# A change to a kernel

A Trainium2 kernel in Tile. Each change is traced through the code before it is run; then its result is given, and at the end why.

## The inputs

From the reference program:

~~~python
D_MODEL = 2048
BATCH = 1
SEQ = 512
DEPTH = 1
DEC_BATCH = 8
DEC_SEQ = 16
PAST_LEN = 256
CHUNK = 64
MIX_WIDTH = D_MODEL
CONV_WIDTH = MIX_WIDTH // 2
CONV_KERNEL = 31
CONV_STATE = CONV_KERNEL - 1
HG_WIDTH = MIX_WIDTH - CONV_WIDTH
HG_HEAD_DIM = 128
HG_HEADS = HG_WIDTH // HG_HEAD_DIM
HG_BLOCK = CHUNK // 4
D_FF = ((8 * D_MODEL + 767) // 768) * 256
IN_COLS = 2 * CONV_WIDTH + 4 * HG_WIDTH
SPLITS = [CONV_WIDTH, 2 * CONV_WIDTH, 2 * CONV_WIDTH + HG_WIDTH,
          2 * CONV_WIDTH + 2 * HG_WIDTH, 2 * CONV_WIDTH + 3 * HG_WIDTH]
ALPHA = (2.0 * DEPTH) ** 0.25
BETA = (8.0 * DEPTH) ** -0.25
LN_EPS = 1e-5
kernel_name = "hymba_conformer_hgrn2_stream_step"
_first_inputs = setup_inputs
_narrow_inputs = setup_inputs
~~~

The reference program's inputs, by name, type and shape:

~~~text
x_prompt: float32 [1, 512, 2048]
x_sample: float32 [8, 16, 2048]
cache_conv: float32 [1, 8, 30, 1024]
state_hgrn: float32 [1, 8, 8, 128, 128]
w_in: float32 [1, 2048, 6144]
b_in: float32 [1, 6144]
w_dw: float32 [1, 31, 1024]
b_dw: float32 [1, 1024]
conv_norm_g: float32 [1, 1024]
conv_norm_b: float32 [1, 1024]
hg_lower_bounds: float32 [2, 1024]
hg_norm_g: float32 [1, 128]
w_out: float32 [1, 2048, 2048]
ln1_g: float32 [1, 2048]
ln1_b: float32 [1, 2048]
w_gate: float32 [1, 2048, 5632]
w_up: float32 [1, 2048, 5632]
w_down: float32 [1, 5632, 2048]
ln2_g: float32 [1, 2048]
ln2_b: float32 [1, 2048]
~~~

## The kernel

This version passes the check below. Parts that the changes do not touch are left out, as marked.

~~~python
from collections import deque
from contextlib import ExitStack
import numpy as np
import concourse.bass as bass
import concourse.tile as tile
from concourse import mybir
from concourse._compat import with_exitstack
F32 = mybir.dt.float32
F32R = mybir.dt.float32r
U8 = mybir.dt.uint8
AF = mybir.ActivationFunctionType
ALU = mybir.AluOpType
AX = mybir.AxisListType
PSUM = bass.MemoryType.PSUM
P = 128
D = 2048
KD = D // P
NTOK = 640
TH = NTOK // 2
SEQ = 512
NB = 8
LB = 16
CW = 1024
CT = CW // P
TAPS = 31
HIST = TAPS - 1
HEADS = 8
DFF = 5632
FT = DFF // P
QUADS = FT // 2
PAIRS_OUT = KD // 2
DOWN = (1, 2, 6, 7, 4, 5, 3)
EARLY = 20
ALPHA = 2.0 ** 0.25
EPS = 1e-5
DEFER = 4
NORM_AT = 6
PRODUCTS = ((1, 2), (6, 7), (5, 3), (4,))
STORED = ((4,), (6, 7), (5, 3))
BUDGET = 2.5
PER_TRANSFER = 84
SHARE = 0.8
SPARE = 1.8
MIXERS = "c0 c1 h0 c2 h1 c3 c4 h2 c5 h3 c6 c7 h4 h5 h6 h7".split()
LEVELS = (2, 4, 8, 16, 32, 64)
C_BIN = 0
C_WDW = C_BIN + 48
C_BDW = C_WDW + CT * TAPS
C_CNG = C_BDW + CT
C_CNB = C_CNG + CT
C_LB = C_CNB + CT
C_NG = C_LB + 2 * HEADS
C_L1G = C_NG + 1
C_L1B = C_L1G + KD
C_L2G = C_L1B + KD
C_L2B = C_L2G + KD
NPAR = C_L2B + KD
M_ID = 0
M_ONES = M_ID + P
M_PAIRS = M_ONES + P
M_STREAM = M_PAIRS + P
NCON = M_STREAM + NB
@with_exitstack
def kernel_body(ctx, tc, xT, cacheT, s_in, w_in, w_out, w_last, w_gate, w_up, w_down,
                               params, consts, masks, yT, conv_p, hg_p, conv_s, hg_s):
    nc = tc.nc
    vec, act, pool, pe = nc.vector, nc.scalar, nc.gpsimd, nc.tensor
    cp = ctx.enter_context(tc.tile_pool(name="cp", bufs=1))
    wp = ctx.enter_context(tc.tile_pool(name="wp", bufs=3))
    xp = ctx.enter_context(tc.tile_pool(name="xp", bufs=1))
    tp = ctx.enter_context(tc.tile_pool(name="tp", bufs=4))
    sp = ctx.enter_context(tc.tile_pool(name="sp", bufs=2))
    dp = ctx.enter_context(tc.tile_pool(name="dp", bufs=1, space=bass.MemoryType.DRAM))
    pg = ctx.enter_context(tc.tile_pool(name="pg", bufs=2, space=PSUM))
    ph = ctx.enter_context(tc.tile_pool(name="ph", bufs=2, space=PSUM))
    def psg():
        return pg.tile([P, 2, 512], F32, tag="g", name="psg")
    def psd():
        return ph.tile([P, 2, 512], F32, tag="h", name="psd")
    def psh():
        return ph.tile([P, 1024], F32, tag="h", name="psh")
    def tmp(shape=(P, NTOK)):
        return tp.tile(list(shape), F32, tag="tmp", name="tmp")
    ctx.enter_context(tc.manual_schedule(engines={mybir.EngineType.PE, mybir.EngineType.DVE, mybir.EngineType.Activation}))
    mixer = ExitStack()
    hp = mixer.enter_context(tc.tile_pool(name="hp", bufs=1))
    par = cp.tile([P, NPAR], F32, name="par")
    con = cp.tile([P, NCON], F32, name="con")
    msk = cp.tile([P, len(LEVELS), P // 2], U8, name="msk")
    def col(i):
        return par[:, i:i + 1]
    ident = con[:, M_ID:M_ID + P]
    ones = con[:, M_ONES:M_ONES + P]
    pairs = con[:, M_PAIRS:M_PAIRS + P]
    smask = con[:, M_STREAM:M_STREAM + NB]
    eps = cp.tile([P, 1], F32, name="eps")
    vec.memset(eps, EPS)
    warm = cp.tile([P, 1], F32, name="warm")
    def load_constants():
        nc.sync.dma_start(par, params)
        nc.sync.dma_start(con, consts)
        mraw = hp.tile([P, len(LEVELS), P // 2], F32, tag="s0", name="mraw")
        nc.sync.dma_start(mraw, masks)
        pool.tensor_copy(msk, mraw)
    lanes = []
    fillers = deque()
    credit = [0.0]
    def tick(budget=BUDGET):
        credit[0] = min(credit[0], 0.0) + budget
        for g in list(lanes):
            try:
                credit[0] -= next(g)
            except StopIteration:
                lanes.remove(g)
        for g in list(fillers):
            while credit[0] > 0:
                try:
                    cost = next(g)
                except StopIteration:
                    fillers.remove(g)
                    break
                if cost is None:
                    break
                credit[0] -= cost
    def fill():
        try:
            return next(fillers[0])
        except StopIteration:
            fillers.popleft()
            return 0.0
    def finish(g):
        for _ in g:
            pass
    def part(src, hi, lo, lows=None):
        act.copy(hi, src)
        low = lambda: vec.tensor_tensor(lo, src, hi.bitcast(F32), op=ALU.subtract)
        lows.append(low) if lows is not None else low()
    def columns(w, n=4):
        hi, lo = w
        return [(hi[:, P * q:P * (q + 1)], lo[:, P * q:P * (q + 1)]) for q in range(n)]
    feed = deque()
    sources = deque()
    ready = deque()
    lows = deque()
    rings = deque([wp] * 3)
    def take(ahead=None):
        if ahead is None:
            ahead = len(rings) - 1
        while (feed or sources) and len(ready) <= ahead:
            if not sources:
                sources.append(feed.popleft()())
            src = sources.popleft()
            n = src.shape[-1]
            hi, lo = (rings[0].tile([P, 512], F32R, tag=tag, name=tag, bufs=3 if rings[0] is wp else 1)[:, :n]
                      for tag in ("hi", "lo"))
# ... lines 156 to 163 left out
    def settle():
        while lows:
            lows.popleft()()
    def feed_weights(*srcs, offset=2500):
        raws = []
        def width(src):
            return src.shape[-1] * (src.shape[1] if len(src.shape) == 3 else 1)
        def raw():
            if not raws:
                with tc.high_priority(offset=offset):
                    t = wp.tile([P, 1024], F32, tag="raw", name="raw")
# ... lines 175 to 187 left out
    def split(kt, half, src, lows=None):
        t = xp.tile([P, 2, TH], F32R, tag=f"x{kt}_{half}", name="x")
        part(src, t[:, 0], t[:, 1], lows)
        return t[:, 0], t[:, 1]
    background = deque()
    since = [0]
    def mac(out, w, x, start, stop):
        since[0] += 3 * len(x)
        if since[0] >= PER_TRANSFER and background:
            since[0] = 0
            background.popleft()()
        for ps, (xh, xl) in zip(out, x):
            pe.matmul(ps, w[0], xh, start=start, stop=False)
            pe.matmul(ps, w[0], xl, start=False, stop=False)
        for ps, (xh, xl) in zip(out, x):
            pe.matmul(ps, w[1], xh, start=False, stop=stop)
    def gemm(xs, out, done, each=None):
        for u in range(4):
            ws = take()
            for q in range(4):
                kt = 4 * u + q
                mac(out, ws[q], xs[kt], kt == 0, kt == KD - 1)
            tick()
            settle()
            if u == 3:
                credit[0] -= done() or 0.0
            if each:
                each(u)
    xs = {}
    def load_x(kt):
        t = tmp()
        with tc.high_priority(offset=5000):
            nc.sync.dma_start(t, xT[:, kt])
        xs[kt] = [split(kt, h, t[:, TH * h:TH * (h + 1)]) for h in range(2)]
    def first_pair(outs):
        load_x(0)
        for u in range(4):
            ws = []
            for i, out in enumerate(outs):
                ws.append(take(0 if u == 0 else 1 if u < 3 else None))
                if u == 0 and i == 0:
                    continue
                for kt in range(4 * u, 4 * u + 4):
                    if kt + 1 < KD and kt + 1 not in xs:
                        load_x(kt + 1)
                    for j in range(2) if u == 0 else (i,):
                        mac(outs[j], ws[j][kt % 4], xs[kt], kt == 0, kt == KD - 1)
            if u == 1:
                load_constants()
# ... lines 237 to 239 left out
    lbt = cp.tile([P, 5 * HEADS], F32, name="lbt")
    lm, e0, e1, lb, oml = (lbt[:, HEADS * i:HEADS * (i + 1)] for i in range(5))
    def lower_bounds():
        l0, l1 = par[:, C_LB:C_LB + HEADS], par[:, C_LB + HEADS:C_LB + 2 * HEADS]
        vec.tensor_tensor(lm, l0, l1, op=ALU.max)
        vec.tensor_tensor(e0, l0, lm, op=ALU.subtract)
        vec.tensor_tensor(e1, l1, lm, op=ALU.subtract)
        act.activation(e0, e0, AF.Exp)
        act.activation(e1, e1, AF.Exp)
        vec.tensor_tensor(e1, e0, e1, op=ALU.add)
        vec.reciprocal(e1, e1)
        vec.tensor_tensor(lb, e0, e1, op=ALU.mult)
        vec.tensor_scalar(oml, lb, -1.0, 1.0, op0=ALU.mult, op1=ALU.add)
    def log_rsqrt(dst, v):
        act.activation(dst, v, AF.Ln)
        yield 0.0
        act.activation(dst, dst, AF.Exp, scale=-0.5)
    def newton(dst, v, scr):
        vec.tensor_tensor(scr, dst, dst, op=ALU.mult)
        vec.scalar_tensor_tensor(scr, scr, -0.5, v, op0=ALU.mult, op1=ALU.mult)
        vec.scalar_tensor_tensor(dst, scr, 1.5, dst, op0=ALU.add, op1=ALU.mult)
    def both(ps):
        return ps[:, :, :TH]
    def by_half(t):
        return t.rearrange("p (h n) -> p h n", h=2)
    HALF = QUADS * P
    s_d = {i: [dp.tile([P, HALF], F32, name=f"s{i}_{p}") for p in range(PAIRS_OUT)] for i in (5, 7, 6, 3)}
    def quarter_of(p, r, c):
        return w_down[2 * p + r, :, HALF * c:HALF * (c + 1)]
    def weight_sums():
        for terms in (lambda p: [(5, quarter_of(p, 1, 0), quarter_of(p, 1, 1)),
                                 (7, quarter_of(p, 0, 0), quarter_of(p, 1, 0))],
                      lambda p: [(6, s_d[5][p], quarter_of(p, 0, 0))],
                      lambda p: [(3, s_d[6][p], quarter_of(p, 0, 1))]):
            for p in range(PAIRS_OUT):
                for i, *two in terms(p):
                    for j in range(2):
                        out, x, y = (t[:, HALF // 2 * j:HALF // 2 * (j + 1)] for t in (s_d[i][p], *two))
                        background.append(lambda out=out, x=x, y=y: (act.dma_start(out, x),
                                                                     pool.dma_start(out, y, accum_op=ALU.add)))
    mixed = {}
    def new_mixed(i):
        if i % 2 == 0:
            mixed[i // 2, "pair"] = xp.tile([P, 2, NTOK], F32, tag=f"mx{i // 2}", name="mx")
        mixed[i] = mixed[i // 2, "pair"][:, i % 2]
        return mixed[i]
    def conv_tile(c):
        pb = psg()
        pa = psh().rearrange("p (h n) -> p h n", h=2) if c == 0 else psg()
        cv = new_mixed(c)
        u = hp.tile([P, HIST + SEQ], F32, tag="u", name="u", bufs=2)
        us = hp.tile([P, NB, HIST + LB], F32, tag="us", name="us", bufs=2)
        pool.memset(u[:, :HIST], 0.0)
        hist = tmp((P, NB, HIST))
        pool.dma_start(hist, cacheT[c])
        pool.tensor_copy(us[:, :, :HIST], hist)
        def streams(ap):
            return ap.rearrange("p (b l) -> p b l", b=NB)
        def gate():
            act.activation(by_half(cv), both(pb), AF.Sigmoid, bias=col(C_BIN + CT + c))
        def glu():
            for out, a, g in ((u[:, HIST:HIST + TH], pa[:, 0, :TH], cv[:, :TH]),
                              (u[:, HIST + TH:], pa[:, 1, :SEQ - TH], cv[:, TH:SEQ]),
                              (us[:, :, HIST:], streams(pa[:, 1, SEQ - TH:TH]), streams(cv[:, SEQ:]))):
                vec.scalar_tensor_tensor(out, a, col(C_BIN + c), g, op0=ALU.add, op1=ALU.mult)
            st = tmp((P, HIST * (NB + 1)))
            pool.tensor_copy(st[:, :HIST], u[:, SEQ:])
            pool.tensor_copy(streams(st[:, HIST:]), us[:, :, LB:])
            pool.dma_start(conv_p[c], st[:, :HIST])
            pool.dma_start(conv_s[c], st[:, HIST:])
            fillers.append(conv_taps(c, u, us))
            return 1.0
        oa, ob = [pa[:, 0, :TH], pa[:, 1, :TH]], [pb[:, 0, :TH], pb[:, 1, :TH]]
        if c == 0:
            first_pair([oa, ob])
            gate()
            glu()
        else:
            gemm(xs, ob, gate)
            gemm(xs, oa, glu)
    taps_done = [0]
    def conv_taps(c, u, us):
        cv = mixed[c]
        yp, ys = cv[:, :SEQ], cv[:, SEQ:].rearrange("p (b l) -> p b l", b=NB)
        w0 = C_WDW + c * TAPS
        for j in range(TAPS):
            for y, x in ((yp, u[:, j:j + SEQ]), (ys, us[:, :, j:j + LB])):
                if j == 0:
                    vec.tensor_scalar(y, x, col(w0), col(C_BDW + c), op0=ALU.mult, op1=ALU.add)
                else:
                    vec.scalar_tensor_tensor(y, x, col(w0 + j), y, op0=ALU.mult, op1=ALU.add)
            yield 0.93
        conv_sum(c)
        taps_done[0] += 1
        yield 0.7
    csum = sp.tile([P, NTOK], F32, tag="sums", name="csum")
    def conv_sum(c):
        if c == 1:
            vec.tensor_tensor(csum, mixed[0], mixed[1], op=ALU.add)
        elif c > 1:
            vec.tensor_tensor(csum, csum, mixed[c], op=ALU.add)
    def mean_of(t, out, n):
        for i in range(0, n, TH):
            j = i // TH
            pe.matmul(out[:, 512 * j:512 * j + TH], ones, t[:, i:i + TH], start=True, stop=True)
    def conv_norm():
        yield 0.0
        mean = psh()
        mean_of(csum, mean, NTOK)
        mv, *spare = [sp.tile([P, NTOK], F32, tag=tag, name="cn") for tag in ("xr", "xr", "sums")]
        act.activation(by_half(mv), by_half_ps(mean), AF.Copy, scale=float(D // CW))
        yield 0.0
        for c in range(CT + 2):
            if c < CT:
                vec.tensor_tensor(mixed[c], mixed[c], mv, op=ALU.subtract)
            if c == 2:
                vec.tensor_copy(csum, spare[0])
            elif c > 2:
                vec.tensor_tensor(csum, csum, spare[c % 2], op=ALU.add)
            if 0 < c <= CT:
                act.activation(spare[(c - 1) % 2], mixed[c - 1], AF.Square)
            yield 1.4
        var = psh()
        mean_of(csum, var, NTOK)
        rs, (v, sc) = csum, spare
        act.activation(by_half(v), by_half_ps(var), AF.Identity, bias=eps, scale=float(D // CW))
        yield from log_rsqrt(rs, v)
        yield 0.0
        newton(rs, v, sc)
        yield 2.2
        for c in range(CT + 2):
            if c < CT:
                vec.tensor_tensor(mixed[c], mixed[c], rs, op=ALU.mult)
            if c > 1:
                vec.tensor_tensor(mixed[c - 2], mixed[c - 2], spare[c % 2], op=ALU.mult)
            if 0 < c <= CT:
                for func, out in ((AF.Sigmoid, spare[(c - 1) % 2]), (AF.Identity, mixed[c - 1])):
                    act.activation(out, mixed[c - 1], func, bias=col(C_CNB + c - 1), scale=col(C_CNG + c - 1))
            yield 1.4
    def by_half_ps(ps):
        return ps.rearrange("p (h n) -> p h n", h=2)[:, :, :TH]
    qm = hp.tile([P, NB, P], F32, name="qm")
    pool.memset(qm, 0.0)
    def silu_from(ps, dst, bias):
        sg = tmp()
        act.activation(by_half(sg), both(ps), AF.Sigmoid, bias=bias)
        vec.scalar_tensor_tensor(by_half(dst), both(ps), bias, by_half(sg), op0=ALU.add, op1=ALU.mult)
    def wide(tag):
        return sp.tile([P, NTOK], F32, tag=tag, name=tag, bufs=1)
    def blk(t, c):
        return t[:, P * c:P * (c + 1)]
    def chunks(t, n):
        return t[:, :P * n].rearrange("p (c t) -> p c t", t=P)
    def transposed(src, dst=None):
        ps = psh()
        for c in range(5):
            pe.transpose(blk(ps, c), blk(src, c), ident)
        if dst is not None:
            act.copy(dst, ps[:, :NTOK])
        return ps
    def head(h, each=None):
        nt = 2 * CT + h
        f, k, q, late = wide("a0"), wide("a1"), wide("a2"), {}
        def out():
            ps = psg()
            return ps, [ps[:, 0, :TH], ps[:, 1, :TH]]
        def forget():
            sf = tmp()
            act.activation(by_half(sf), both(pf), AF.Sigmoid, bias=col(C_BIN + nt + HEADS))
            vec.tensor_scalar(f, sf, oml[:, h:h + 1], lb[:, h:h + 1], op0=ALU.mult, op1=ALU.add)
            vec.tensor_scalar(k, f, -1.0, 1.0, op0=ALU.mult, op1=ALU.add)
            return 0.8
        def query():
            silu_from(pq, q, col(C_BIN + nt))
            lanes.append(recurrence(h, f, k, q, late))
            return 0.8
        def value():
            late["v"] = wide("a4")
            act.activation(by_half(late["v"]), both(pi), AF.Identity, bias=col(C_BIN + nt + 2 * HEADS))
        def output_gate():
            late["g"] = wide("a7")
            silu_from(pgt, late["g"], col(C_BIN + nt + 3 * HEADS))
            return 0.8
        pf, o = out()
        gemm(xs, o, forget)
        pq, o = out()
        gemm(xs, o, query)
        pi, o = out()
        gemm(xs, o, value)
        pgt, o = out()
        gemm(xs, o, output_gate, each)
    def recurrence(h, f, k, q, late):
        s0 = hp.tile([P, NB, P], F32, tag="s0", name="s0")
        pool.dma_start(s0, s_in[:, h].rearrange("b k v -> k b v"))
        a = wide("a3")
        def upper(t, c, m):
            return blk(t, c).rearrange("p (b two m) -> p b two m", two=2, m=m)[:, :, 1]
        ps = psh()
        for c in range(5):
            even = blk(q, c).rearrange("p (b two) -> p b two", two=2)[:, :, 0]
            pe.matmul(blk(ps, c)[:, :P // 2], blk(k, c), even, start=True, stop=True)
        fv, kv, qv = (t.rearrange("p (b two) -> p b two", two=2) for t in (f, k, q))
        vec.tensor_tensor(kv[:, :, 0:1], kv[:, :, 0:1], fv[:, :, 1:2], op=ALU.mult)
        yield -0.5
        for c in range(5):
            odd = blk(q, c).rearrange("p (b two) -> p b two", two=2)[:, :, 1]
            pe.matmul(blk(ps, c)[:, P // 2:], blk(k, c), odd, start=True, stop=True)
        by_pair = a.rearrange("p (c b two) -> p c two b", two=2, b=P // 2)
        for two in range(2):
            vec.tensor_tensor(by_pair[:, :, two], chunks(ps, 5)[:, :, P // 2 * two:P // 2 * (two + 1)],
                              pairs[:, P // 2 * two:P // 2 * (two + 1)].unsqueeze(1).to_broadcast([P, 5, P // 2]),
                              op=ALU.mult)
        tt = hp.tile([P, NTOK], F32, tag="tt", name="tt")
        t = tt[:, :NTOK // 2]
        vec.tensor_tensor(t.unsqueeze(2), fv[:, :, 0:1], fv[:, :, 1:2], op=ALU.mult)
        vec.tensor_tensor(qv[:, :, 0:1], qv[:, :, 0:1], fv[:, :, 0:1], op=ALU.mult)
        vec.tensor_tensor(qv[:, :, 1:2], qv[:, :, 1:2], t.unsqueeze(2), op=ALU.mult)
        off = NTOK // 2
        yield 0.9
        vt, kt = wide("a6"), wide("a5")
        for i, m in enumerate(LEVELS):
            if m == 16:
                transposed(late["v"], vt)
            nblk = 5 if m < LB else 4
            n = P * nblk
            ps = psh()
            for c in range(nblk):
                pe.matmul(ps[:, P // 2 * c:P // 2 * (c + 1)], blk(k, c), upper(q, c, m), start=True, stop=True)
            by_block = {"m": m, "b": P // (2 * m)}
            vec.copy_predicated(
                a[:, :n].rearrange("p (c b two m) -> p c b two m", two=2, **by_block)[:, :, :, 1],
                msk[:, i].rearrange("p (b m) -> p b m", m=m).unsqueeze(1).to_broadcast([P, nblk, P // (2 * m), m]),
                ps[:, :n // 2].rearrange("p (c b m) -> p c b m", **by_block))
            nb = n // (2 * m)
            tv = t[:, :2 * nb].rearrange("p (b two) -> p b two", two=2)
            kv = k[:, :n].rearrange("p (b two m) -> p b two m", two=2, m=m)[:, :, 0]
            qv = q[:, :n].rearrange("p (b two m) -> p b two m", two=2, m=m)[:, :, 1]
            vec.tensor_tensor(kv, kv, tv[:, :, 1:2].to_broadcast([P, nb, m]), op=ALU.mult)
            vec.tensor_tensor(qv, qv, tv[:, :, 0:1].to_broadcast([P, nb, m]), op=ALU.mult)
            t2 = tt[:, off:off + nb]
            off += nb
            vec.tensor_tensor(t2.unsqueeze(2), tv[:, :, 0:1], tv[:, :, 1:2], op=ALU.mult)
            if m == 8:
                t16 = t2
                pool.tensor_copy(stream_blocks(qm), q[:, SEQ:].rearrange("p (b l) -> p b l", b=NB))
            t = t2
            yield 0.3
        t128 = t
        vms = []
        for g in range(2):
            vm = tmp((P, 4, P))
            vec.tensor_tensor(vm, blk(vt, 4).unsqueeze(1).to_broadcast([P, 4, P]),
                               smask[:, 4 * g:4 * g + 4].unsqueeze(2).to_broadcast([P, 4, P]), op=ALU.mult)
            vms.append(vm)
        transposed(k, kt)
        yield -0.5
        pk, pks = psh(), psh()
        for c in range(4):
            pe.matmul(blk(pk, c), blk(kt, c), blk(vt, c), start=True, stop=True)
        st = hp.tile([P, 4, P], F32, tag="st", name="st")
        vec.tensor_copy(st[:, 0], blk(pk, 0))
        for c in range(1, 4):
            vec.scalar_tensor_tensor(st[:, c], st[:, c - 1], t128[:, c:c + 1], blk(pk, c),
                                     op0=ALU.mult, op1=ALU.add)
        pool.dma_start(hg_p[h], st[:, 3])
        for g in range(2):
            pe.matmul(pks[:, 512 * g:512 * (g + 1)], blk(kt, 4), vms[g], start=True, stop=True)
        yield -1.4
        po = psh()
        for c in range(5):
            pe.matmul(blk(po, c), blk(a, c), blk(vt, c), start=True, stop=c == 0)
            if 0 < c < 4:
                pe.matmul(blk(po, c), blk(q, c), st[:, c - 1], start=False, stop=True)
        for b in range(NB):
            pe.matmul(blk(po, 4), qm[:, b], s0[:, b], start=False, stop=b == NB - 1)
        for b in range(NB):
            vec.scalar_tensor_tensor(s0[:, b], s0[:, b], t16[:, 32 + b:33 + b], blk(pks, b),
                                     op0=ALU.mult, op1=ALU.add)
        pool.dma_start(hg_s[:, h].rearrange("b k v -> k b v"), s0)
        sq = tmp()
        act.activation(sq, po[:, :NTOK], AF.Square)
        yield -1.5
        sm = hp.tile([P, 3, 5], F32, tag="sm", name="sm", bufs=2)
        ms, rs, sc = sm[:, 0], sm[:, 1], sm[:, 2]
        vec.tensor_reduce(ms, chunks(sq, 5), AX.X, ALU.add)
        vec.tensor_scalar(ms, ms, 1.0 / P, EPS, op0=ALU.mult, op1=ALU.add)
        act.activation(rs, ms, AF.Sqrt)
        yield 0.8
        vec.reciprocal(rs, rs)
        newton(rs, ms, sc)
        on = tmp()
        vec.tensor_tensor(chunks(on, 5), chunks(po, 5), rs.unsqueeze(2).to_broadcast([P, 5, P]), op=ALU.mult)
        yield 1.2
        pt = transposed(on)
        mx = new_mixed(CT + h)
        vec.scalar_tensor_tensor(mx, pt[:, :NTOK], col(C_NG), late["g"], op0=ALU.mult, op1=ALU.mult)
        yield 0.3
    def stream_blocks(t):
        base = t[:, 0, :LB]
        return bass.AP(base.tensor, base.offset, [list(base.ap[0]), [P + LB, NB], [1, LB]])
    ms = {kt: [None, None] for kt in range(KD)}
    def split_mixed(kt, h):
        ms[kt][h] = split(kt, h, mixed[kt][:, TH * h:TH * (h + 1)])
    def split_early(u):
        for kt in range(4 * u, min(4 * u + 4, KD - 1)):
            split_mixed(kt, 0)
        if u == 0:
            raw = wp.tile([P, 1024], F32, tag="raw", name="raw")
            nc.sync.dma_start(raw[:, :DEFER * P], w_last)
            last_w.extend(hp.tile([P, HIST + SEQ], F32R, tag="u", name="wl", bufs=2) for _ in range(2))
            part(raw[:, :DEFER * P], *(t[:, :DEFER * P] for t in last_w))
    last_w = []
    def split_second():
        for kt in range(KD - 1):
            split_mixed(kt, 1)
            yield 0.8
    for u in range(4):
        feed_weights(*(w_in[n][:, u // 2, 512 * (u % 2):512 * (u % 2 + 1)] for n in (0, CT)), offset=5000)
    for job in MIXERS[1:]:
        i = int(job[1])
        tiles = (CT + i, i) if job[0] == "c" else [2 * CT + HEADS * g + i for g in (1, 0, 2, 3)]
        for n in tiles:
            for u in range(2):
                feed_weights(w_in[n][:, u])
    for h in range(2):
        for n in range(KD):
            for u in range(2):
                feed_weights(w_out[n][:, u, :1024 - P * (u == 1 and h == 0 and n < DEFER)])
    products = [((w_gate, w_up)[i % 2][i // 2], i < EARLY) for i in range(2 * QUADS)]
    for wq, _ in products[:EARLY]:
        for s in range(2):
            feed_weights(wq[s, 0, :, :512], wq[s, 1, :, :512])
    conv_tile(0)
    weight_sums()
    for job in MIXERS[1:]:
        i = int(job[1])
        if job[0] == "h":
            if i == NORM_AT:
                while fillers:
                    fill()
                lanes.append(conv_norm())
            head(i, split_early if i == HEADS - 1 else None)
            continue
        while taps_done[0] < i - 1:
            fill()
        conv_tile(i)
    fillers.append(split_second())
    res = {}
    hs = {kt: [None, None] for kt in range(KD)}
    def half(t, h):
        return t[:, TH * h:TH * (h + 1)]
    def res_pair(p, h):
        return res[p][:, :, TH * h:TH * (h + 1)]
    def pair_tmp():
        return tmp((P, 2, TH))
    def accumulate(sums, t, first):
        if first:
            vec.tensor_copy(sums, t)
        else:
            vec.tensor_tensor(sums, sums, t, op=ALU.add)
    def project(h, sums):
        pend = []
        if h == 0:
            wl = columns(last_w, DEFER)
        for p in range(KD // 2):
            ps = psg()
            xr = sp.tile([P, 2, TH], F32, tag="xr", name="xr")
            pool.dma_start(xr, xT[:, 2 * p:2 * p + 2, TH * h:TH * (h + 1)])
            wait = h == 0 and 2 * p < DEFER
            for j in range(2):
                kt = 0
                while kt < KD - wait:
                    for w in take():
                        mac([ps[:, j, :TH]], w, [ms[kt][h]], kt == 0, kt == KD - 1)
                        kt += 1
                    if kt in (8, KD - wait):
                        tick(SPARE)
                    settle()
            pend.append((p, ps, xr))
            if wait and 2 * p + 2 < DEFER:
                continue
            if wait:
                while lanes:
                    tick(SPARE)
                split_mixed(KD - 1, 0)
                split_mixed(KD - 1, 1)
                for p2, ps2, _ in pend:
                    for j in range(2):
                        mac([ps2[:, j, :TH]], wl[2 * p2 + j], [ms[KD - 1][h]], False, True)
                while fillers:
                    fill()
            for p2, ps2, xr2 in pend:
                if h == 0:
                    res[p2] = xp.tile([P, 2, NTOK], F32, tag=f"mx{p2}", name="res")
# ... lines 634 to 637 left out
    def mean_pair(sums, out):
        for j in range(2):
            pe.matmul(out, ones, sums[:, j], start=j == 0, stop=j == 1)
    def across(t):
        return t.unsqueeze(1).to_broadcast([P, 2, TH])
    h_d = [dp.tile([P, 2, NTOK], F32, name=f"h_d{p}") for p in range(KD // 2)]
    PAIRS = [0, 4, 1, 5, 2, 6, 3, 7]
    def norm1(h, sums):
# ... lines 646 to 672 left out
        def run(n=4):
            n = min(n, len(lows))
            for _ in range(n):
                lows.popleft()()
            return 0.45 * n
        def affine(p):
            r = res_pair(p, h)
            for j in range(2):
                n = 2 * p + j
                act.activation(r[:, j], r[:, j], AF.Identity, bias=col(C_L1B + n), scale=col(C_L1G + n))
                if h == 0 or n >= KD // 2:
                    hs[n][h] = split(n, h, r[:, j], lows)
            if h == 1:
                pool.dma_start(h_d[p], res[p])
        if h == 0:
# ... lines 688 to 694 left out
            affine(p)
        else:
            for i in range(0, KD // 2, 2):
                for p in PAIRS[i:i + 2]:
# ... lines 699 to 715 left out
    def pair_sums():
        return sp.tile([P, 2, TH], F32, tag="sums", name="sums")
# ... lines 718 to 722 left out
    gp = ctx.enter_context(tc.tile_pool(name="gp", bufs=5))
    rings.append(gp)
    KH = KD // 2
    b11, b21 = [hs[k][0] for k in range(KH)], [hs[KH + k][0] for k in range(KH)]
    t1, t2, t3, t4 = [], [], [], []
    def combine(k):
        lower, upper = res[k // 2][:, k % 2], res[k // 2 + KH // 2][:, k % 2]
        h11, h12, h21, h22 = half(lower, 0), half(lower, 1), half(upper, 0), half(upper, 1)
        ta, tb = pair_tmp(), pair_tmp()
        vec.tensor_tensor(ta[:, 0], h12, h11, op=ALU.subtract)
        vec.tensor_tensor(ta[:, 1], h22, ta[:, 0], op=ALU.subtract)
        vec.tensor_tensor(tb[:, 0], h22, h12, op=ALU.subtract)
        vec.tensor_tensor(tb[:, 1], ta[:, 1], h21, op=ALU.subtract)
        return ta, tb
    def combined(k, ta, tb, lows):
        m = xp.tile([P, 2, 2, TH], F32R, tag=f"mx{k // 2 + KH // 2 * (k % 2)}", name="t12")
        part(ta, m[:, 0], m[:, 1], lows)
        t1.append((m[:, 0, 0], m[:, 1, 0]))
        t2.append((m[:, 0, 1], m[:, 1, 1]))
        m = sp.tile([P, 2, TH], F32R, tag=f"a{k}", name="t3", bufs=1)
        part(tb[:, 0], m[:, 0], m[:, 1], lows)
        t3.append((m[:, 0], m[:, 1]))
        t4.append(split(k, 1, tb[:, 1], lows))
    later = deque()
    def follow(budget=SHARE):
        spent = 0.0
        while later and spent < budget:
            cost, f = later.popleft()
            f()
            spent += cost
        return spent
    between = deque()
    def product(out, x, s):
        while between and (cost := next(between[0], None)) != SHARE:
            if cost is None:
                between.popleft()
        for q, c in enumerate(take()):
            k = 4 * s + q
            mac([out], c, [x[k]], k == 0, k == KH - 1)
        settle()
        follow()
    def early(store):
        ps = psg()
# ... lines 766 to 771 left out
        def first():
            act.copy(t[:, 0], ps[:, 0, :TH])
        def second():
            vec.tensor_tensor(t[:, 1], t[:, 0], ps[:, 1, :TH], op=ALU.add)
            pool.dma_start(store, t)
        later.extend([(SHARE, first), (0.4, second)])
        tick()
    def feed_quad(wq, stored):
        for s in range(2):
            a, mixes = {}, {}
            def mix(x, y, op):
                t = gp.tile([P, 512], F32, tag="S", name="S")
                vec.tensor_tensor(t, x, y, op=op)
                return t
            def raw(name, s=s, a=a):
                if not a:
                    with tc.high_priority(offset=2500):
                        for i in range(2):
                            t = wp.tile([P, 1024], F32, tag="raw", name="raw")
                            nc.sync.dma_start(t, wq[s, i])
                            a[f"1{i + 1}"], a[f"2{i + 1}"] = t[:, :512], t[:, 512:]
                return a[name]
            def s1(name, mixes=mixes, raw=raw):
                mixes[1] = mix(raw("21"), raw("22"), ALU.add)
                return raw(name)
            def s2(mixes=mixes, raw=raw):
                mixes[2] = mix(mixes[1], raw("11"), ALU.subtract)
                return mixes[2]
            forms = {
# ... lines 801 to 805 left out
                3: lambda raw=raw, mixes=mixes: mix(raw("12"), mixes[2], ALU.subtract),
                4: (lambda s1=s1: s1("22")) if stored else lambda raw=raw: raw("22"),
            }
            for i in sum(STORED if stored else PRODUCTS, ()):
                feed.append(forms[i])
    banks = [psg, psd]
    def quad(stored, c11, c12, c21, c22, upper, lower):
        groups = PRODUCTS if stored is None else STORED
        bank = {}
        for group in groups:
# ... lines 816 to 821 left out
        def add(out, x, i, op=ALU.add):
            return 0.4, lambda: vec.tensor_tensor(out, x, bank[i], op=op)
        sums = {
            2: [(0.0, lambda: act.copy(p1, bank[1])), add(c11, p1, 2)],
            7: [add(u[:, 1], p1, 6), add(u2[:, 0], u[:, 1], 7)],
            3: [add(c22, u2[:, 0], 5), add(u2[:, 1], u[:, 1], 5), add(c12, u2[:, 1], 3), (0.7, upper)],
        }
        sums.setdefault(4 if stored is None else 7, []).append(add(c21, u2[:, 0], 4, ALU.subtract))
        if stored is not None:
            pool.dma_start(p1, stored[:, 0])
# ... lines 832 to 840 left out
    act_d = [dp.tile([P, 2, NTOK], F32, name=f"act_d{j}") for j in range(QUADS)]
    t1_d = [dp.tile([P, 2, TH], F32, name=f"t1_d{jj}") for jj in range(QUADS // 2)]
    t2_d = [dp.tile([P, 2, TH], F32, name=f"t2_d{jj}") for jj in range(QUADS // 2)]
    def swiglu(j):
        stored = early_d[2 * j:2 * j + 2] if 2 * j < EARLY else [None, None]
        g = [sp.tile([P, NTOK], F32, tag="xr", name="gu") for _ in range(2)]
        def silu(e):
            sg = tmp()
            act.activation(sg, g[e], AF.Sigmoid)
            later.append((0.7, lambda: vec.tensor_tensor(g[e], g[e], sg, op=ALU.mult)))
        quad(stored[0], half(g[0], 0), half(g[0], 1), half(g[1], 0), half(g[1], 1),
             lambda: silu(0), lambda: silu(1))
        v = [tmp() for _ in range(2)]
        def store(e):
            vec.tensor_tensor(g[e], g[e], v[e], op=ALU.mult)
            pool.dma_start(act_d[j][:, e], g[e])
# ... lines 857 to 868 left out
    def space(n):
        kind, k = spaces[n % len(spaces)]
        if kind == "a":
            return sp.tile([P, 2, TH], F32R, tag=f"a{k}", name="b", bufs=1)
        return xp.tile([P, 2, TH], F32R, tag=f"x{k}_{int(kind == 'y')}", name="b")
    def loads(i, jj):
        parts = {1: ("11",), 2: ("21",), "t1": ("12", "11"), 6: ("22", "t1"), 7: ("22", "12"), 4: ("t2", "21"),
                 5: ("t1",), 3: ("22",)}[i]
        if i == 1:
            tags = ["pre", "pre", "a4", "a5", "a6", "a7", "pre", "pre", "tmp", "tmp", "pre"][jj:jj + 1]
        elif i == "t1":
            tags = ["pre", "pre"]
        elif i == 3:
            tags = ["pre", "a4", "pre", "a5"][jj % 4:jj % 4 + 1]
        elif len(parts) == 1:
            tags = [("tmp", "pre")[jj % 4 < 2]]
        else:
            tags = [("pre", "pre"), ("tmp", "tmp"), ("tmp", "tmp")][jj % 3]
        out = []
        for tag, name in zip(tags, parts):
            if tag == "pre":
                t = gp.tile([P, 2, TH], F32, tag="pre", name="pre", bufs=2)
            elif tag == "xr":
                t = sp.tile([P, 2, TH], F32, tag="xr", name="pre2")
            elif tag[0] == "a":
                t = sp.tile([P, 2, TH], F32, tag=tag, name="pre1", bufs=1)
            else:
                t = pair_tmp()
            if name in ("t1", "t2"):
                src = (t1_d, t2_d)[name == "t2"][jj]
            else:
                src = half3(act_d[jj + QUADS // 2 * (int(name[0]) - 1)], int(name[1]) - 1)
            with tc.high_priority(offset=2500 if i == 1 else 0):
                pool.dma_start(t, src)
            out.append(t)
        return out
    def half3(t, h):
        return t[:, :, TH * h:TH * (h + 1)]
# ... lines 907 to 931 left out
    def first_sums(jj):
        got = loads("t1", jj)
        yield 0.0
        for _ in range(6):
            yield SHARE
        vec.tensor_tensor(got[0], got[0], got[1], op=ALU.subtract)
        yield 0.85
        pool.dma_start(t1_d[jj], got[0])
    def begin():
        if not fillers:
            fillers.append(prepare(DOWN[0]))
        fill()
    def down_weights(i, p, j, n):
        w = {1: lambda: quarter_of(p, 0, 0), 2: lambda: quarter_of(p, 0, 1), 4: lambda: quarter_of(p, 1, 1)}
        return (w[i]() if i in w else s_d[i][p])[:, P * j:P * (j + n)]
    def runs(i):
        if i == DOWN[0]:
            return [(range(q, q + 4), [(j, min(4, QUADS - j)) for j in range(0, QUADS, 4)]) for q in (0, 4)]
        return [((p,), [(j, min(8, QUADS - j)) for j in range(0, QUADS, 8)]) for p in range(PAIRS_OUT)]
    def feed_down(i):
        for group, turns in runs(i):
            for j, n in turns:
                step = 2 if n == 4 else 1
                for p in group[::step]:
                    feed_weights(*(down_weights(i, p + e, j, n) for e in range(step)))
    acts = []
    early_d = []
    after = []
# ... lines 960 to 963 left out
    for i in range(EARLY):
        early_d.append(dp.tile([P, 2, TH], F32, name=f"early{i}"))
# ... lines 966 to 972 left out
    def quarter(p, r, h):
        return res[p][:, r, TH * h:TH * (h + 1)]
    def down(i, done, between=None):
# ... lines 976 to 982 left out
        for group, turns in runs(i):
# ... lines 984 to 989 left out
            for j0, n in turns:
                for p in group:
                    progress[1] = p
                    if i == DOWN[0] and j0 == 4 * (1 + p % 4):
                        res[p] = xp.tile([P, 2, NTOK], F32, tag=f"mx{p}", name="res")
                        act.dma_start(res[p], h_d[p])
                    j = j0
                    while j < j0 + n:
# ... lines 998 to 1005 left out
                        if between is not None and p == PAIRS_OUT - 1:
                            between.popleft()() if between else None
                    if j == QUADS:
                        for q in ([p] if len(group) == 1 else [p - 1, p] if p % 2 else []):
                            later.extend(done(q, bank[q]))
    def bank_pair():
        banks.reverse()
        return banks[0]()[:, :, :TH]
    def one_bank():
        return bank_pair()[:, 0]
    def add(out, x, i=ALU.add, cost=0.5):
        return cost, lambda: vec.tensor_tensor(out, out, x, op=i)
    def twice(x):
        return x.unsqueeze(1).to_broadcast([P, 2, TH])
    def lower(p):
        return res[p][:, 1].rearrange("p (h t) -> p h t", h=2)
    def done1(p, x):
        two = res[p].rearrange("p r (h t) -> p r h t", h=2)
        return [(0.85, lambda r=r, op=op: vec.scalar_tensor_tensor(two[:, r], two[:, r], ALPHA, twice(x),
                                                                   op0=ALU.mult, op1=op))
                for r, op in ((0, ALU.add), (1, ALU.subtract))]
    def done2(p, x):
        return [add(quarter(p, 0, 0), x)]
    def done6(p, x):
        return [add(lower(p), twice(x), cost=0.85), add(quarter(p, 0, 1), x, ALU.subtract)]
    def done7(p, x):
        return [add(lower(p), twice(x), ALU.subtract, cost=0.85)]
    sums0 = []
    def done4(p, x):
        if p == 0:
            sums0.append(sp.tile([P, 2, TH], F32, tag="xr", name="sums0"))
        return [add(quarter(p, 1, 0), x, ALU.subtract),
                (0.85, lambda: accumulate(sums0[0], res_pair(p, 0), p == 0))]
    first = []
    def done5(p, x):
        if p == 0:
            first.append(sp.tile([P, 2, TH], F32, tag="xr", name="first"))
        return [add(quarter(p, 1, 1), x), add(quarter(p, 0, 1), x, ALU.subtract),
                (0.5, lambda: accumulate(first[0][:, 0], quarter(p, 1, 1), p == 0))]
    def pivot():
        mean = one_bank()
        pe.matmul(mean, ones, first[0][:, 0], start=True, stop=True)
        m = first[0][:, 1]
        act.activation(m, mean, AF.Copy, scale=2.0)
        yield 0.0
        for p in range(PAIRS_OUT):
            r = res_pair(p, 1)
            vec.tensor_tensor(r, r, across(m), op=ALU.subtract)
            yield 0.85
# ... lines 1055 to 1088 left out
    def norm2(stat, sums, squares):
# ... lines 1090 to 1094 left out
        def off(p):
            pair = bank_pair()
            for j in range(2):
                pe.matmul(pair[:, j], ident, res_pair(p, 1)[:, j], start=True, stop=False)
                pe.matmul(pair[:, j], ident, m, start=False, stop=True)
            centre[p] = pair
        theirs = deque(p for p in range(PAIRS_OUT) if p not in own)
        for _ in range(3):
            off(theirs.popleft())
        vec.tensor_tensor(v, stat[1], sq, op=ALU.subtract)
        vec.tensor_scalar(v, v, 0.0, EPS, op0=ALU.max, op1=ALU.add)
# ... lines 1106 to 1110 left out
        for p in range(PAIRS_OUT):
            r = res_pair(p, 1)
            if p in own:
                vec.tensor_tensor(r, r, across(rs), op=ALU.mult)
            else:
                vec.tensor_tensor(r, centre.pop(p), across(rs), op=ALU.mult)
                if theirs:
                    off(theirs.popleft())
            scaled(p, 1, vec if p in (5, 7) else None)
    def normed(p, h, eng, rs):
        r = res_pair(p, h)
        eng.tensor_tensor(r, r, across(rs), op=ALU.mult)
    def scaled(p, h, second=None):
        r = res_pair(p, h)
        for j in range(2):
            n = 2 * p + j
            g, b = col(C_L2G + n), col(C_L2B + n)
            if j and second is not None:
                second.tensor_scalar(r[:, j], r[:, j], g, b, op0=ALU.mult, op1=ALU.add)
            else:
                act.activation(r[:, j], r[:, j], AF.Identity, bias=b, scale=g)
        nc.sync.dma_start(yT[2 * p:2 * p + 2, :, TH * h:TH * (h + 1)].rearrange("n p t -> p n t"), r)
# ... lines 1133 to 1143 left out
    def total(j, terms, start, stop):
        for i, t in enumerate(terms):
            pe.matmul(stat[0][j], ones, t, start=start and i == 0, stop=stop and i == len(terms) - 1)
    def square(out, x):
        return 0.0, lambda: act.activation(out, x, AF.Square)
    def done3(p, x):
        r = quarter(p, 0, 1)
        if p == PAIRS_OUT - 1:
            last.append((r, x))
            return []
        pair, sq = res_pair(p, 1), pair_tmp()
        return [add(r, x), square(sq, pair), (0.85, lambda: accumulate(sums, pair, p == 0)),
                (0.85, lambda: accumulate(squares, sq, p == 0))]
    last = []
    def most():
        r, sq = quarter(PAIRS_OUT - 1, 1, 1), tmp((P, TH))
        act.activation(warm, eps, AF.Ln)
        act.activation(sq, r, AF.Square)
        def sum_up():
            pair = bank_pair()
            stat.append([pair[:, 0], pair[:, 1]])
            for j, t, partial in ((0, r, sums), (1, sq, squares)):
                total(j, [partial[:, 0], partial[:, 1], t], True, False)
        return sum_up
    rest = []
    down(DOWN[-1], done3, deque([lambda: None, lambda: None, lambda: rest.append(most()),
                                 lambda: None, lambda: rest.pop()()]))
    assert not fillers and not lanes
    (r, x), sq = last[0], tmp((P, TH))
    vec.tensor_tensor(r, r, x, op=ALU.add)
    act.activation(sq, r, AF.Square)
    total(0, [r], False, True)
    total(1, [sq], False, True)
    norm2(stat[0], sums, squares)
def _layout(inp):
    f = lambda a: np.ascontiguousarray(a)
    x = np.concatenate([inp["x_prompt"].reshape(SEQ, D), inp["x_sample"].reshape(NB * LB, D)], axis=0)
    def tiles(w):
        n = w.shape[1] // P
        return f(w.reshape(2, 8, P, n, P).transpose(3, 2, 0, 1, 4).reshape(n, P, 2, 1024))
    def quads(w):
        return f(w.reshape(2, 2, 4, P, QUADS, 2, P).transpose(4, 1, 0, 3, 5, 2, 6).reshape(QUADS, 2, 2, P, 1024))
    def cols(v):
        return v.reshape(-1, P).T
# ... lines 1188 to 1196 left out
    for j in range(2):
        t = 2 * np.arange(P // 2) + j
        con[t, M_PAIRS + P // 2 * j + t // 2] = 1.0
        con[t - j, M_PAIRS + P // 2 * j + t // 2] = 1.0
    con[i, M_STREAM + i // LB] = 1.0
    msk = np.zeros((P, len(LEVELS), P // 2), np.float32)
    for j, m in enumerate(LEVELS):
        t = i.reshape(-1, 2, m)[:, 1].reshape(1, -1)
        msk[:, j] = (i[:, None] // (2 * m) == t // (2 * m)) & ((i[:, None] // m) % 2 == 0)
    return {
        "xT": f(x.reshape(NTOK, KD, P).transpose(2, 1, 0)),
        "cacheT": f(inp["cache_conv"][0].reshape(NB, HIST, CT, P).transpose(2, 3, 0, 1)),
        "s_in": f(inp["state_hgrn"][0]),
        "w_in": tiles(inp["w_in"][0]),
# ... lines 1211 to 1216 left out
        "consts": con,
        "masks": msk,
    }
_OUTS = [("yT", (KD, P, NTOK)), ("conv_p", (CT, P, HIST)), ("hg_p", (HEADS, P, P)),
         ("conv_s", (CT, P, NB * HIST)), ("hg_s", (NB, HEADS, P, P))]
def kernel(**inputs):
    import concourse.bacc as bacc
    from concourse.bass_utils import run_bass_kernel_spmd
    arrays = _layout({k: np.asarray(v) for k, v in inputs.items()})
    nc = bacc.Bacc("TRN2", target_bir_lowering=False, num_devices=1)
    args = [nc.dram_tensor(n, a.shape, mybir.dt.from_np(a.dtype), kind="ExternalInput").ap()
            for n, a in arrays.items()]
    args += [nc.dram_tensor("o_" + n, s, F32, kind="ExternalOutput").ap() for n, s in _OUTS]
# ... lines 1230 to 1234 left out
    return (np.ascontiguousarray(y[:SEQ]).reshape(1, SEQ, D),
            np.ascontiguousarray(y[SEQ:]).reshape(NB, LB, D),
            np.ascontiguousarray(cvp.reshape(CW, HIST).T).reshape(1, 1, HIST, CW),
            np.ascontiguousarray(hgp).reshape(1, 1, HEADS, P, P),
            np.ascontiguousarray(cvs.reshape(CW, NB, HIST).transpose(1, 2, 0)).reshape(1, NB, HIST, CW),
            np.ascontiguousarray(hgs).reshape(1, NB, HEADS, P, P))
~~~

## The check

Each version is built for the chip and then run in the instruction-level simulator with its race detector on. The run must end, and the outputs must be finite and agree with the reference within bounds. A version can fail by a data race, a semaphore race, a deadlock, NaN or inf, wrong values, a read of memory that it has not written, or a refusal by the build. The simulator fills memory that was never written with NaN and refuses most reads of bytes that still belong to an earlier tile. Tile gives a tile its slot at its first write; tiles of one tag take their slots in the order in which the code first writes them, while other ready work may be reordered; a deadlock over slots is found when the kernel is built. The race detector takes semaphore waits and drains, with what follows from them, as order. Queue order serves between TensorE's matmuls and transposes, except in the row-tile case below; on another engine it does not order a compute instruction's write after an earlier compute instruction's read, whatever the distance. It also counts as data races, when nothing orders them, two engines on one PSUM bank and 32-partition quadrant, reads included; two matmuls from different row tiles of one tiling mode into one bank and quadrant; and two Pool instructions in which different Q7 cores both read or both write the same 16 partitions, the cores being counted from each operand's start partition. A wait on an engine's compute instruction covers its earlier compute instructions. Most reads of SBUF or PSUM bytes last written under another tensor's name are refused, padding included.

## Change 1, to the kernel above

~~~diff
--- before.py
+++ after.py
@@ -42,6 +42,7 @@
 SHARE = 0.8
 SPARE = 1.8
 MIXERS = "c0 c1 h0 c2 h1 c3 c4 h2 c5 h3 c6 c7 h4 h5 h6 h7".split()
+STRIP = 2 * LB
 LEVELS = (2, 4, 8, 16, 32, 64)
 C_BIN = 0
 C_WDW = C_BIN + 48
@@ -380,6 +381,10 @@
         return ps.rearrange("p (h n) -> p h n", h=2)[:, :, :TH]
     qm = hp.tile([P, NB, P], F32, name="qm")
     pool.memset(qm, 0.0)
+    parity = hp.tile([P, 2], F32, name="parity")
+    vec.tensor_reduce(parity, smask.rearrange("p (g two) -> p two g", two=2), AX.X, ALU.add)
+    def strip(g):
+        return slice(STRIP * g, STRIP * (g + 1))
     def silu_from(ps, dst, bias):
         sg = tmp()
         act.activation(by_half(sg), both(ps), AF.Sigmoid, bias=bias)
@@ -463,13 +468,16 @@
             nblk = 5 if m < LB else 4
             n = P * nblk
             ps = psh()
+            rows = m if 2 * m == P else P
             for c in range(nblk):
-                pe.matmul(ps[:, P // 2 * c:P // 2 * (c + 1)], blk(k, c), upper(q, c, m), start=True, stop=True)
+                pe.matmul(ps[:rows, P // 2 * c:P // 2 * (c + 1)], blk(k, c)[:, :rows], upper(q, c, m),
+                          start=True, stop=True)
             by_block = {"m": m, "b": P // (2 * m)}
             vec.copy_predicated(
-                a[:, :n].rearrange("p (c b two m) -> p c b two m", two=2, **by_block)[:, :, :, 1],
-                msk[:, i].rearrange("p (b m) -> p b m", m=m).unsqueeze(1).to_broadcast([P, nblk, P // (2 * m), m]),
-                ps[:, :n // 2].rearrange("p (c b m) -> p c b m", **by_block))
+                a[:rows, :n].rearrange("p (c b two m) -> p c b two m", two=2, **by_block)[:, :, :, 1],
+                msk[:rows, i].rearrange("p (b m) -> p b m", m=m).unsqueeze(1)
+                .to_broadcast([rows, nblk, P // (2 * m), m]),
+                ps[:rows, :n // 2].rearrange("p (c b m) -> p c b m", **by_block))
             nb = n // (2 * m)
             tv = t[:, :2 * nb].rearrange("p (b two) -> p b two", two=2)
             kv = k[:, :n].rearrange("p (b two m) -> p b two m", two=2, m=m)[:, :, 0]
@@ -485,12 +493,9 @@
             t = t2
             yield 0.3
         t128 = t
-        vms = []
-        for g in range(2):
-            vm = tmp((P, 4, P))
-            vec.tensor_tensor(vm, blk(vt, 4).unsqueeze(1).to_broadcast([P, 4, P]),
-                               smask[:, 4 * g:4 * g + 4].unsqueeze(2).to_broadcast([P, 4, P]), op=ALU.mult)
-            vms.append(vm)
+        vm = tmp((P, 2, P))
+        vec.tensor_tensor(vm, blk(vt, 4).unsqueeze(1).to_broadcast([P, 2, P]),
+                          parity.unsqueeze(2).to_broadcast([P, 2, P]), op=ALU.mult)
         transposed(k, kt)
         yield -0.5
         pk, pks = psh(), psh()
@@ -502,16 +507,18 @@
             vec.scalar_tensor_tensor(st[:, c], st[:, c - 1], t128[:, c:c + 1], blk(pk, c),
                                      op0=ALU.mult, op1=ALU.add)
         pool.dma_start(hg_p[h], st[:, 3])
-        for g in range(2):
-            pe.matmul(pks[:, 512 * g:512 * (g + 1)], blk(kt, 4), vms[g], start=True, stop=True)
+        for g in range(P // STRIP):
+            pe.matmul(pks[:, 256 * g:256 * (g + 1)], blk(kt, 4)[strip(g)], vm[strip(g)], start=True, stop=True)
         yield -1.4
         po = psh()
         for c in range(5):
             pe.matmul(blk(po, c), blk(a, c), blk(vt, c), start=True, stop=c == 0)
             if 0 < c < 4:
                 pe.matmul(blk(po, c), blk(q, c), st[:, c - 1], start=False, stop=True)
-        for b in range(NB):
-            pe.matmul(blk(po, 4), qm[:, b], s0[:, b], start=False, stop=b == NB - 1)
+        for j in range(2):
+            for g in range(P // STRIP):
+                b = 2 * g + j
+                pe.matmul(blk(po, 4)[strip(g)], qm[:, b, strip(g)], s0[:, b], start=False, stop=j == 1)
         for b in range(NB):
             vec.scalar_tensor_tensor(s0[:, b], s0[:, b], t16[:, 32 + b:33 + b], blk(pks, b),
                                      op0=ALU.mult, op1=ALU.add)
~~~

### Trace

1. Hunks in order.
 - `STRIP = 2 * LB` gives 32.
 - `parity` is a new [P, 2] tile in `hp`. A VectorE reduce fills it from `smask`, which is `con[:, M_STREAM:M_STREAM + NB]`. `strip(g)` is the slice 32g to 32g+32.
 - In the level loop, `rows` is 64 when m = 64 and 128 otherwise. It narrows the matmul's stationary columns, its PSUM partitions, and the three operands of `copy_predicated`.
 - The two `vm` tiles of [P, 4, P] (tag `tmp`) become one of [P, 2, P], built with `parity`.
 - The `pks` matmuls go from two with K = 128 to four with K = 32, at partitions 0, 32, 64 and 96, each 256 columns wide.
 - The eight stream matmuls into `blk(po, 4)` are cut to 32 output partitions each and reordered, j outside g.

2. `parity`, shape first. `smask.rearrange("p (g two) -> p two g", two=2)` turns 8 columns into [P, 2, 4], and the reduce over X leaves [P, 2]. `con[i, M_STREAM + i // LB] = 1.0` sets column p // 16 on partition p, so parity[p, two] would be 1 where (p // 16) % 2 == two. Partition 20 is stream 1, giving (0, 1); partition 127 is stream 7, giving (0, 1). The arithmetic is right, and a VectorE reduce along the free dimension over SBUF fp32 is legal.

3. Who writes `con` before that read? The only printed writer is `nc.sync.dma_start(con, consts)`, inside `load_constants`. The printed call to it is in `first_pair`, under `if u == 1:`. `first_pair` is called from `conv_tile` when `c == 0`, and `conv_tile(0)` stands far down the body, after all the `feed_weights` calls for `w_in`, `w_out` and the products. The new line

 `vec.tensor_reduce(parity, smask.rearrange(...), AX.X, ALU.add)`

 stands directly in the kernel body beside `pool.memset(qm, 0.0)`, between the definitions of `by_half_ps` and `silu_from`. It therefore executes while the body is still defining helpers.

4. Could an omitted line load `con` earlier? The omissions before this point are lines 156 to 163 (inside `take`), 175 to 187 (around `feed_weights`) and 237 to 239 (the tail of `first_pair`). The first and last lie in function bodies, and none of those functions is called before the parity line: the first `feed_weights` call, in `for u in range(4):`, and the `conv_tile(0)` call both come after it. Lines 175 to 187 run up to `def split`, inside or just after `feed_weights`, and nothing printed suggests a load there. In the code before the change, `ident`, `ones`, `pairs` and `smask` are views only; each engine read of them lies inside a helper that runs after u == 1 of `first_pair`. The vector memset of `eps` in the early body reads no loaded constant.

5. What does the early read meet? Dependencies are tracked from accesses in the order the code makes them. The reduce comes first and the DMA second, so the DMA can only be made to wait for the read (write after read), never the reverse. VectorE is also under `manual_schedule`, so the reduce stays near the head of its stream. A tile gets its slot at its first write, and `con` has had none. On any schedule the reduce reads `con` bytes that nobody has written. No wait closes this; it is a read of unwritten memory.

6. Level loop. For m = 64, `blk(k, c)[:, :64]` gives M = 64 and writes `ps[:64, 64c:64c+64]` for c = 0 to 3. The mask for that level is true only where `(i // 64) % 2 == 0`, i.e. rows 0 to 63, so rows 64 to 127 of `a` need no change. `copy_predicated` reads exactly PSUM rows 0 to 63, which are written. For m = 2, rows = 128 and nothing changes; for m = 16, nblk = 4 and rows = 128. Sound.

7. `vm` values. vm[p, two, v] = v[p] * parity[p, two]. For g = 0, rows 0 to 31 hold streams 0 and 1, and columns 0 to 255 of `pks` receive blocks 0 and 1. For g = 3, rows 96 to 127 hold streams 6 and 7, and columns 768 to 1023 receive blocks 6 and 7. `blk(pks, b)` later reads the matching block. With a valid `parity` these values would be right. One `tmp` tile fewer per head only eases that tag.

8. `pks` banks. `psh` is [P, 1024] fp32, two banks of 512 columns. g = 0 takes columns 0 to 255 and g = 1 takes 256 to 511, both bank 0; g = 2 and 3 share bank 1. Each output covers all 128 partitions, hence all four quadrants. The operands start at partitions 0 and 32, so g = 0 and g = 1 use different 32-row tiles in one tiling mode. Does queue order suffice? The Trainium skill's PSUM page says different row tiles may not access one bank at the same time and that software must order them; the page's measured case raised error 1004 or gave silently wrong sums. Nothing stands between the consecutive matmuls, and the check counts precisely this pair as a data race. A second fault, reached in the first head.

9. Do the `start=True` flags on those four harm each other? The bit clear of g = 1 covers bank 0, but g = 0 is a complete single-matmul group, so no sum is lost there.

10. Stream matmuls. `stream_blocks(qm)` steps P + LB, so qm[:, b] holds its queries at columns 16b to 16b+15; b = 2g + j lies inside strip g (b = 5: columns 80 to 95, strip 64 to 95). The other columns are zero from the memset. Each output is `blk(po, 4)` partitions 32g to 32g+31, in bank 1, where `blk(a, 4)` with start=True has already set the bits. K is 128 throughout, so there is one row tile spanning all rows; only column tiles differ, in separate quadrants. j = 0 then j = 1 accumulate into the same strip. This part is sound.

11. Weighing. Two faults stand. The row-tile race in `pks` is certain once head 0 reaches its recurrence. The read of `con` by the `parity` reduce is also certain, and it lies among the first VectorE instructions, long before any head. If it ran on NaN fill, NaN would follow in `parity`, but the read itself is what the check refuses. The forecast is a failure, first met as a read of memory never written.

Verdict before the run: it reads memory that it has not written, or goes out of bounds (chance of passing: 2 in 100).

### Result

The version read memory that it had not written, or went out of bounds.

~~~text
RuntimeError: Attempt to read data for sbuf tensor con_84 (id: 7) accessed memory that's uninitialized
~~~

## Trying a fix

Steps 3 to 5 found it: uninitialized `con_84` is `con`, read by the `parity` reduce before `load_constants`. The reduce must follow `conv_tile(0)`. Step 8's race also needs mending: two 64-row strips, one per `pks` bank, with a four-column mask.

~~~diff
--- before.py
+++ after.py
@@ -382,6 +382,5 @@
     qm = hp.tile([P, NB, P], F32, name="qm")
     pool.memset(qm, 0.0)
-    parity = hp.tile([P, 2], F32, name="parity")
-    vec.tensor_reduce(parity, smask.rearrange("p (g two) -> p two g", two=2), AX.X, ALU.add)
+    parity = hp.tile([P, 4], F32, name="parity")
     def strip(g):
         return slice(STRIP * g, STRIP * (g + 1))
@@ -494,7 +493,7 @@
             yield 0.3
         t128 = t
-        vm = tmp((P, 2, P))
-        vec.tensor_tensor(vm, blk(vt, 4).unsqueeze(1).to_broadcast([P, 2, P]),
-                          parity.unsqueeze(2).to_broadcast([P, 2, P]), op=ALU.mult)
+        vm = tmp((P, 4, P))
+        vec.tensor_tensor(vm, blk(vt, 4).unsqueeze(1).to_broadcast([P, 4, P]),
+                          parity.unsqueeze(2).to_broadcast([P, 4, P]), op=ALU.mult)
         transposed(k, kt)
         yield -0.5
@@ -508,6 +507,7 @@
                                      op0=ALU.mult, op1=ALU.add)
         pool.dma_start(hg_p[h], st[:, 3])
-        for g in range(P // STRIP):
-            pe.matmul(pks[:, 256 * g:256 * (g + 1)], blk(kt, 4)[strip(g)], vm[strip(g)], start=True, stop=True)
+        for g in range(2):
+            rows = slice(P // 2 * g, P // 2 * (g + 1))
+            pe.matmul(pks[:, 512 * g:512 * (g + 1)], blk(kt, 4)[rows], vm[rows], start=True, stop=True)
         yield -1.4
         po = psh()
@@ -578,4 +578,5 @@
             feed_weights(wq[s, 0, :, :512], wq[s, 1, :, :512])
     conv_tile(0)
+    vec.tensor_reduce(parity, smask.rearrange("p (g four) -> p four g", four=4), AX.X, ALU.add)
     weight_sums()
     for job in MIXERS[1:]:
~~~

The reduce now follows the DMA into `con` in code order, so it waits for it, and it precedes the first head. Rows 0 to 63 write only bank 0 of `pks` and rows 64 to 127 only bank 1, so no bank meets two row tiles. `parity` grows to 16 bytes per partition. The 32-partition output strips in `po` have not yet run and are the main remaining doubt. Chance of passing: 85 in 100.

The patched version passed the check.

The run confirms the patched version as a whole, the 32-partition `po` strips included; no hunk was tested alone, and it was not run on a chip. The patch cures both faults: the read follows the load, and each `pks` bank has one row tile. It gives up the K = 32 strips and the two-column mask for K = 64 and four columns. The reduce could also stand in `recurrence` for head 0.

## Why change 1 failed

The deciding rule is the check's: no read of memory that the version has not written. Tile takes dependencies in the order in which the code makes the accesses, so a later load can be made to wait for the read, never the read for the load. Before the change that place only took views of `con`; its engine reads lay in helpers that run after the load.

For the second fault the check's rule on row tiles decides: two matmuls from different row tiles of one tiling mode may not meet in one bank and quadrant unordered, and queue order does not serve there. Before the change both `pks` matmuls had K = 128, and each filled its own bank.

On a chip (not run) the reduce would take whatever SBUF held. `parity` is computed once and never refreshed, so the error passes through `vm` and `pks` into `s0` and `hg_s`: harm, by the code's data flow.

The trace in hindsight. The forecast before the first run was right. Steps 3 to 5 decided it, and they hold.

Step 4 leaned on left-out lines 175 to 187; the message settles that no load covered this read.

The second fault of step 8, K = 32 row tiles sharing a bank, was not reached by the failing run, and no run shows it alone.

To carry over. When a change adds a read of a tile, or of a view of one, find where the code writes the bytes that are read (for a load inside a helper, the call that traces it) and check that this comes before the new read, since dependencies follow trace order.
